# A change to a kernel

A Trainium2 kernel in Tile. Each change is traced through the code before it is run; then its result is given, and at the end why.

## The inputs

From the reference program:

~~~python
D_MODEL = 1024
BATCH = 1
SEQ = 256
DEPTH = 1
HEAD_DIM = 64
SWA_Q_HEADS = 8
SWA_KV_HEADS = 2
SWA_GROUP = SWA_Q_HEADS // SWA_KV_HEADS
WINDOW = 128
FOX_HEADS = 8
Q_BLOCK = 128
N_EXPERTS = 32
TOP_K = 4
D_FF = D_MODEL
SWIGLU_LIMIT = 7.0
SWIGLU_ALPHA = 1.702
EXPERT_BLOCK = 256
LN_EPS = 1e-5
DEEPNORM_ALPHA = (2.0 * DEPTH) ** 0.25
DEEPNORM_BETA = (8.0 * DEPTH) ** -0.25
SWA_Q_W = SWA_Q_HEADS * HEAD_DIM
SWA_KV_W = SWA_KV_HEADS * HEAD_DIM
FOX_W = FOX_HEADS * HEAD_DIM
IN_SPLITS = (SWA_Q_W, SWA_KV_W, SWA_KV_W, FOX_W, FOX_W, FOX_W, FOX_HEADS, D_MODEL, D_MODEL)
IN_WIDTH = sum(IN_SPLITS)
kernel_name = 'hybrid_swa_sink_fox_moe_deepnorm'
_drawn_inputs = setup_inputs
def setup_inputs(seed: int = 0) -> dict:
    key = jax.random.key(seed)
    ks = jax.random.split(key, 20)
    beta = DEEPNORM_BETA
    def dense(k, shape, fan_in, scale=1.0):
        return jax.random.normal(k, shape, jnp.float32) * (scale * fan_in ** -0.5)
    kin = jax.random.split(ks[0], len(IN_SPLITS))
    in_scales = (1.0, 1.0, beta, 1.0, 1.0, beta, 1.0, 1.0, 1.0)
    w_in = jnp.concatenate([dense(kin[i], (DEPTH, D_MODEL, w), D_MODEL, in_scales[i]) for i, w in enumerate(IN_SPLITS)], axis=-1)
    return {
        'x': jax.random.normal(ks[1], (BATCH, SEQ, D_MODEL), jnp.float32),
        'w_in': w_in,
        'b_forget': 2.0 + 4.0 * jax.random.uniform(ks[2], (DEPTH, FOX_HEADS), jnp.float32),
        'sink': 0.5 * jax.random.normal(ks[3], (DEPTH, SWA_KV_HEADS, SWA_GROUP), jnp.float32),
        'w_proj_swa': dense(ks[4], (DEPTH, SWA_Q_W, D_MODEL), SWA_Q_W, beta),
        'w_proj_fox': dense(ks[5], (DEPTH, FOX_W, D_MODEL), FOX_W, beta),
        'w_out': dense(ks[6], (DEPTH, D_MODEL, D_MODEL), D_MODEL, beta),
        'ln1_g': 1.0 + 0.02 * jax.random.normal(ks[7], (DEPTH, D_MODEL), jnp.float32),
        'ln1_b': 0.02 * jax.random.normal(ks[8], (DEPTH, D_MODEL), jnp.float32),
        'w_router': dense(ks[9], (DEPTH, D_MODEL, N_EXPERTS), D_MODEL),
        'b_router': 0.01 * jax.random.normal(ks[10], (DEPTH, N_EXPERTS), jnp.float32),
        'w_gate_up': dense(ks[11], (DEPTH, N_EXPERTS, D_MODEL, 2 * D_FF), D_MODEL, beta),
        'b_gate_up': 0.01 * jax.random.normal(ks[12], (DEPTH, N_EXPERTS, 2 * D_FF), jnp.float32),
        'w_down': dense(ks[13], (DEPTH, N_EXPERTS, D_FF, D_MODEL), D_FF, beta),
        'b_down': 0.01 * jax.random.normal(ks[14], (DEPTH, N_EXPERTS, D_MODEL), jnp.float32),
        'ln2_g': 1.0 + 0.02 * jax.random.normal(ks[15], (DEPTH, D_MODEL), jnp.float32),
        'ln2_b': 0.02 * jax.random.normal(ks[16], (DEPTH, D_MODEL), jnp.float32),
    }
def setup_inputs(seed=0):
    import zlib
    import numpy as np
    out = dict(_drawn_inputs(seed))
    spreads = {}
    factors = {'b_forget': 41.224,
     'sink': 24.195,
     'b_router': 6.54,
     'b_gate_up': 26.253,
     'b_down': 8.0,
     'ln2_g': 8.11,
     'ln2_b': 8.14}
    for name, (base, spread) in spreads.items():
        noise = np.random.default_rng([zlib.crc32(name.encode()), seed]).standard_normal(out[name].shape)
        drawn = base * np.exp(spread * noise) if base else spread * noise
        out[name] = __import__('jax').numpy.asarray(drawn.astype(out[name].dtype))
    for name, factor in factors.items():
        out[name] = (out[name] * factor).astype(out[name].dtype)
    return out
~~~

## The kernel

This version passes the check below. Parts that the changes do not touch are left out, as marked.

~~~python
import math
from contextlib import ExitStack
import numpy as np
import concourse.bass as bass
import concourse.tile as tile
from concourse import mybir
from concourse.bass import ds
F32 = mybir.dt.float32
F32R = mybir.dt.float32r
I32 = mybir.dt.int32
AF = mybir.ActivationFunctionType
OP = mybir.AluOpType
AX = mybir.AxisListType
ET = mybir.EngineType
PSUM = bass.MemoryType.PSUM
P = 128
D = 1024
T = 256
NE = 32
CAP = 64
NEXTRA = T // CAP - 1
NSLOT = 16
OVER = 12
REST = 10
SMALL = 20
EPS = 1e-5
ALPHA = 2.0 ** 0.25
BIG = 1.0e30
QA, KA, VA, QF, KF, VF, FL, GA, GF, WIN = 0, 512, 640, 768, 1280, 1792, 2304, 2312, 3336, 4360
def layer(tc, x, w_in, b_forget, sink, w_proj_swa, w_proj_fox, w_out, ln1_g, ln1_b, w_router, b_router,
          w_gate_up, b_gate_up, w_down, b_down, ln2_g, ln2_b, out):
    nc = tc.nc
    x, w_in, out = x[0], w_in[0], out[0]
    w_gate_up, w_down = w_gate_up[0], w_down[0]
    pe, act, dve, pool, sp = nc.tensor, nc.scalar, nc.vector, nc.gpsimd, nc.sync
    def row_bcast(ap, n):
        return bass.AP(tensor=ap.tensor, offset=ap.offset, ap=[[0, P], [1, n]])
    with ExitStack() as ctx:
        per = ctx.enter_context(tc.tile_pool(name="per", bufs=1))
        slot_of = [4, 5, 1, 0, 7, 8, 2, 3, 9, 6]
        small = ExitStack()
        slots = {i: small.enter_context(tc.tile_pool(name=f"slot{i}", bufs=1, side="right")) for i in reversed(slot_of)}
        ctx.enter_context(tc.manual_schedule())
        def slot_tile(i, dt=F32):
            return slots[i].tile([P, 4096], dt, name="w", tag="w")
        h_perm = per.tile([P, 2, 8, P], F32, name="h_perm")
        ident = per.tile([P, P], F32, name="ident")
        bT = per.tile([P, 8, 2, NE], F32, name="bT")
        iota_s = per.tile([P, CAP], F32, name="iota_s")
        posm = per.tile([P, 2, NE], F32, name="posm")
        gate = per.tile([P, 2, NE], F32, name="gate")
        novf = per.tile([1, 1], I32, name="novf")
        oexp = per.tile([1, NSLOT], I32, name="oexp")
        ooff = per.tile([P, NSLOT], F32, name="ooff")
        cnt = per.tile([P, NE], F32, name="cnt")
        ones = per.tile([P, P], F32, name="ones")
        eps = per.tile([P, 1], F32, name="eps")
        gcol = per.tile([P, 2, 8], F32, name="gcol")
        warm = per.tile([P, 1], F32, name="warm")
        tri = per.tile([P, P], F32, name="tri")
        alpha_i = per.tile([P, P], F32, name="alpha_i")
        top = per.tile([P, 2, 8], F32, name="top")
        mask = per.tile([P, 2, NE], F32, name="mask")
        sel = per.tile([P, 2, 4, NE], F32, name="sel")
        def carve(tl, state, shape):
            n = int(np.prod(shape))
            v = tl[:, state[0]:state[0] + n]
            state[0] += n
            assert state[0] <= 4096
            names = "abcd"[:len(shape)]
            if len(shape) > 1:
                v = v.rearrange("p (" + " ".join(names) + ") -> p " + " ".join(names),
                                **{k: s for k, s in zip(names, shape)})
            return v
        flip = [0]
        def evac(dst, src, scale=None):
            flip[0] ^= 1
            if flip[0]:
                act.activation(dst, src, AF.Copy, scale=1.0 if scale is None else scale)
            elif scale is None:
                dve.tensor_copy(dst, src)
            else:
                dve.tensor_scalar(dst, src, scale, None, op0=OP.mult)
        def table(func):
            act.activation(warm, eps, func)
        def split(hi, lo, src):
            act.activation(hi, src, AF.Copy)
            dve.tensor_tensor(lo, src, hi.bitcast(F32), op=OP.subtract)
        items = [("G", 0, q) for q in range(4)]
# ... lines 90 to 93 left out
        def fetch(kind, e, q, r, n=1):
            src, m = (w_gate_up, 2) if kind == "G" else (w_down, 4)
            src = src[e].rearrange("a (p c) n -> p (a c) n", c=8)[:, m * q:m * q + m * n, :]
            sp.dma_start(r.rearrange("p (c n) -> p c n", c=m * n), src)
        def fetch_last(k, r):
            src = w_down[NE - 1].rearrange("(p c) n -> p c n", c=8)[:, :, 512 * k:512 * k + 512]
            dst = r.rearrange("p (c n) -> p c n", c=8)
            cuts = (0, 2, 4, 6, 7, 8) if k else (0, 4, 6, 7, 8)
            for c0, c1 in zip(cuts, cuts[1:]):
                sp.dma_start(dst[:, c0:c1], src[:, c0:c1])
        def big_tile():
            return big[nxt[0] // 2 % 5].tile([P, 2 * 4096], F32, name="ww", tag="ww")
        def load_next(n=1):
            while n > 0 and nxt[0] < len(items):
                i = nxt[0]
                kind, e, q = items[i]
                if i < SMALL:
                    where[kind, e, q] = slot_tile(slot_of[i % 10])
                    fetch(kind, slice(e, e + 1), q, where[kind, e, q])
                    m = 1
                else:
                    if not big:
                        small.close()
                        for u in reversed(range(5)):
                            big.append(ctx.enter_context(tc.tile_pool(name=f"two{u}", bufs=1, side="right")))
                        big.reverse()
                    r = big_tile()
                    for a in range(2):
                        where[kind, e, q + a] = r[:, 4096 * a:4096 * a + 4096]
                    if i + 2 < len(items):
                        fetch(kind, slice(e, e + 1), q, r, 2)
                    else:
                        for k in range(2):
                            fetch_last(k, where[kind, e, k])
                    m = 2
                nxt[0] += m
                n -= m
# ... lines 131 to 145 left out
        with tc.tile_pool(name="hd", bufs=1) as hd:
            x_sb = hd.tile([P, 2, D], F32, name="x_sb")
            for t in range(2):
                sp.dma_start(x_sb[:, t], x[t * P:(t + 1) * P])
            wr = hd.tile([P, 8, NE], F32, name="wr")
            brt = hd.tile([P, NE], F32, name="brt")
            lnr = hd.tile([16, P], F32, name="lnr")
            SUBS = [[(KA, 128)], [(VA, 128), (FL, 8)], [(QA, 128), (QA + 256, 128)], [(QA + 128, 128), (QA + 384, 128)]]
# ... lines 154 to 156 left out
            def load_in(i):
                r = waits[i % 3 if i < 12 else i % 2]
                n = sum(m for _, m in SUBS[i])
                raws[i] = []
                o = 0
                for n0, m in SUBS[i]:
                    dst = r[:, 8 * o:8 * (o + m)].rearrange("p (c n) -> p c n", n=m)
                    sp.dma_start(dst, w_in_v[:, :, n0:n0 + m])
                    raws[i].append(dst)
                    o += m
            p2_ctx = ExitStack()
            with ExitStack() as at_ctx:
                at_pool = ExitStack()
                at = at_pool.enter_context(tc.tile_pool(name="at", bufs=1))
                pjp = at_ctx.enter_context(tc.tile_pool(name="pj", bufs=2, space=PSUM))
                scp = at_ctx.enter_context(tc.tile_pool(name="sc", bufs=3, space=PSUM))
                tpp = at_ctx.enter_context(tc.tile_pool(name="tp", bufs=3, space=PSUM))
                for i in range(3):
                    load_in(i)
                jp = kf[:, 0, :P].bitcast(I32)
                pool.iota(jp, pattern=[[1, P]], base=0, channel_multiplier=-1)
                dve.tensor_scalar(ident, jp, 0.0, None, op0=OP.is_equal)
                dve.tensor_scalar(alpha_i, ident, ALPHA, None, op0=OP.mult)
                pool.iota(iota_s, pattern=[[1, CAP]], base=1, channel_multiplier=0,
                          allow_small_or_imprecise_dtypes=True)
                dve.memset(eps, EPS)
                pool.memset(ones, 1.0)
                bfb = at.tile([P, 8], F32, name="bfb")
                sp.dma_start(bfb, row_bcast(b_forget, 8))
                snk = at.tile([P, 8], F32, name="snk")
                sp.dma_start(snk, row_bcast(sink, 8))
                dve.tensor_scalar(tri, jp, 0.0, None, op0=OP.is_ge)
                neg1 = at.tile([P, P], F32R, name="neg1")
                act.activation(neg1, ones, AF.Copy, scale=-1.0)
                odd = at.tile([P, 2], F32, name="odd")
                bgu = s8[:2 * NE, 0:1024]
                for k in range(2):
                    sp.dma_start(bgu[NE * k:NE * k + NE], b_gate_up[0][:, 1024 * k:1024 * k + 1024])
                v = at.tile([P, 2, 640], F32, name="v")
                cau = at.tile([P, 2, P], F32, name="cau")
                swa = at.tile([P, 3, P], F32, name="swa")
                dve.tensor_scalar(cau[:, 1], jp, 0.0, -BIG, op0=OP.is_gt, op1=OP.mult)
                dve.tensor_scalar(swa[:, 1], jp, 0.0, BIG, op0=OP.is_le, op1=OP.mult)
                tmp = cau[:, 0]
                dve.tensor_scalar(tmp, jp, -1.0, None, op0=OP.mult)
                for b in (0, 2):
                    dve.tensor_sub(swa[:, b], tmp, cau[:, 1])
                dve.scalar_tensor_tensor(swa[:, 1], tmp, float(P), swa[:, 1], op0=OP.add, op1=OP.add)
                dve.memset(cau[:, 0], 0.0)
                dve.tensor_reduce(odd[:, 0:1], ident[:, 1::2], axis=AX.X, op=OP.add)
                dve.tensor_reduce(odd[:, 1:2], ident[:, 0::2], axis=AX.X, op=OP.add)
                LF = at.tile([P, 2, 2, P], F32, name="S", bufs=2)
                pool.memset(LF, 0.0)
                x_v = x_sb.rearrange("p t (i c) -> p t c i", c=8)
                def turn_x(t, c0):
                    pt = (tpp if t else pjp).tile([P, 4, P], F32, name="tp" if t else "pj")
                    for c in range(4):
                        pe.transpose(pt[:, c, :], x_v[:, t, c0 + c, :], ident)
                    cs = slice(c0, c0 + 4)
                    split(xh[:, cs, t * P:(t + 1) * P], xl[:, cs, t * P:(t + 1) * P], pt)
                hls = {}
                def split_in(i, parts=(0, 1)):
                    if i >= len(SUBS):
                        return
                    n = sum(m for _, m in SUBS[i])
                    if i not in hls:
                        tl = slot_tile(1 + i % 3, F32R)
                        hls[i] = [tl[:, 8 * n * k:8 * n * (k + 1)].rearrange("p (c n) -> p c n", n=n) for k in (0, 1)]
                    for q in parts:
                        cs = slice(4 * q, 4 * q + 4)
                        for k, r in enumerate(raws[i]):
# ... lines 228 to 231 left out
                            else:
                                split(*[a[:, cs, 128 * k:128 * k + m] for a in hls[i]], r[:, cs])
                    if 1 in parts and i != 11:
                        nx = i + 3 if i < 11 else i + 2
                        if nx < len(SUBS):
                            load_in(nx)
                def projT(i, dst, scale=None):
                    hi, lo = hls[i]
                    n = hi.shape[2] // P
                    pt = pjp.tile([P, 2, T], F32, name="pj")
                    for j in range(n):
                        cs = slice(j * P, (j + 1) * P)
                        for c in range(8):
                            pe.matmul(pt[:, j, :], hi[:, c, cs], xh[:, c, :], start=c == 0, stop=False)
                            pe.matmul(pt[:, j, :], hi[:, c, cs], xl[:, c, :], start=False, stop=False)
                            pe.matmul(pt[:, j, :], lo[:, c, cs], xh[:, c, :], start=False, stop=c == 7)
                    evac(dst, pt if n > 1 else pt[:, 0], scale)
                def projN(i, dst):
                    hi, lo = hls[i]
                    n = hi.shape[2]
                    pt = pjp.tile([P, 2, 256], F32, name="pj")
                    for t in range(2):
                        ts = slice(t * P, (t + 1) * P)
                        for c in range(8):
                            pe.matmul(pt[:, t, :n], xh[:, c, ts], hi[:, c, :], start=c == 0 and t == 0, stop=False)
                            pe.matmul(pt[:, t, :n], xh[:, c, ts], lo[:, c, :], start=False, stop=False)
                            pe.matmul(pt[:, t, :n], xl[:, c, ts], hi[:, c, :], start=False, stop=c == 7 and t == 1)
                    for d, c0, c1 in dst:
                        evac(d, pt[:, :, c0:c1])
                fl = at.tile([P, 2, 8], F32, name="fl")
# ... lines 262 to 272 left out
                lf = at.tile([P, 2, 8], F32, name="lf")
                z, az, e1, u1, ln_u, d1, m1 = [at.tile([P, 2, 8], F32, name=f"lf{i}") for i in range(7)]
# ... lines 275 to 290 left out
                cum = at.tile([P, 2, 384], F32R, name="cum")
                cq = at.tile([P, 2, 8], F32, name="cq")
                def cums():
                    pt = tpp.tile([P, 2, T], F32, name="tp")
# ... lines 295 to 298 left out
                    hi = at.tile([P, 2, T], F32R, name="S", bufs=2)
                    act.activation(hi, pt, AF.Copy)
                    even = hi.bitcast(F32)
                    lo = at.tile([P, 2, T], F32, name="PT")
# ... lines 303 to 307 left out
                    pq = tpp.tile([P, 2, 8], F32, name="tp")
# ... lines 309 to 316 left out
                nsnk = at.tile([P, 8], F32, name="nsnk")
                dve.tensor_scalar(nsnk, snk, -1.0, None, op0=OP.mult)
                st, PTs = {}, {}
                PTb.append(at.tile([P, 2, 384], F32, name="PT"))
                def scores(i):
# ... lines 322 to 324 left out
                    sc = [scp.tile([P, 384], F32, name="sc") for _ in range(2)]
# ... lines 326 to 335 left out
                    S = at.tile([P, 2, 384], F32, name="S", bufs=2)
                    mx = at.tile([P, 2, 2], F32, name="mx", bufs=2)
                    sm = at.tile([P, 2, 2], F32, name="sm", bufs=2)
# ... lines 339 to 358 left out
                    if not fox:
                        es = at.tile([P, 2, 2], F32, name="es", bufs=2)
# ... lines 361 to 369 left out
                def transposes(i):
                    S, PT = st[i], PTb[i % 2]
                    for s in range(2):
                        pt = tpp.tile([P, 384], F32, name="tp")
                        for b in range(3):
                            pe.transpose(pt[:, b * P:(b + 1) * P], S[:, s, b * P:(b + 1) * P], ident)
                        act.activation(PT[:, s], pt, AF.Copy)
                    PTs[i] = PT
                def pv(i):
                    fox, j = divmod(i, 4)
                    PT = PTs[i]
                    yt = tpp.tile([P, T], F32, name="tp")
                    for b, (o0, o1, c0) in enumerate(((0, 256, 0), (128, 256, 256))):
                        for s in range(2):
                            vc = 128 + 64 * (2 * j + s) if fox else 64 * s
                            pe.matmul(yt[64 * s:64 * s + 64, o0:o1], v[:, b, vc:vc + 64],
                                      PT[:, s, c0:c0 + o1 - o0], start=b == 0, stop=b == 1)
                    split(yh[:, fox, j], yl[:, fox, j], yt)
                hl, more2 = {}, []
                def split_u(u):
                    if u >= 32:
                        return
                    w, k = divmod(u, 2)
                    src = wpa[:, w] if w < 4 else wpf[:, w - 4] if w < 8 else wo[(w - 8) // 4][:, w % 4]
                    if 4 < u < 9:
                        w_r = more[:, 1024 * (u - 5):1024 * (u - 4)].rearrange("p (k n) -> p k n", k=2)
                    elif u > 23 and u % 2 == 0:
                        if u == 24:
                            more2.append(slot_tile(9, F32R))
                        w_r = more2[0][:, 512 * (u - 24):512 * (u - 22)].rearrange("p (k n) -> p k n", k=2)
                    else:
                        w_r = p2.tile([P, 2, 512], F32R, name="w_r", bufs=5)
# ... lines 402 to 405 left out
                for i in range(10):
# ... lines 407 to 418 left out
                    if i == 0:
                        pt = tpp.tile([P, 8, 2 * NE], F32, name="tp")
                        for c in range(8):
                            pe.transpose(pt[:, c, :], bgu.rearrange("e (p c) -> e c p", c=8)[:, c, :],
                                         ident[:2 * NE, :2 * NE])
                        act.activation(bT.rearrange("p c k e -> p c (k e)"), pt, AF.Copy)
                        cums()
                        sp.dma_start(wr, w_router[0].rearrange("(c p) e -> p c e", c=8))
                        for k, g in enumerate((ln1_g, ln1_b)):
                            sp.dma_start(lnr[8 * k:8 * k + 8], g[0].rearrange("(c p) -> c p", c=8))
                            sp.dma_start(gcol[:, k], g[0].rearrange("(p c) -> p c", c=8))
                        sp.dma_start(brt, row_bcast(b_router, NE))
                        load_next(2)
                    if i == 7:
                        wpa, wpf = [slot_tile(n).rearrange("p (u n) -> p u n", n=D) for n in (1, 0)]
                        wps = w_proj_swa[0].rearrange("(k j p) n -> k p j n", k=2, p=64)
                        for k in range(2):
                            sp.dma_start(wpa[64 * k:64 * k + 64], wps[k])
                        sp.dma_start(wpf, w_proj_fox[0].rearrange("(j p) n -> p j n", p=P))
                    if i > 7:
                        if i == 8:
                            wo = [slot_tile(2 + k).rearrange("p (u n) -> p u n", n=D) for k in range(2)]
                        sp.dma_start(wo[i - 8], w_out[0].rearrange("(k c p) n -> k p c n", p=P, k=2)[i - 8])
                    if i == 8:
                        at_pool.close()
                        p2 = p2_ctx.enter_context(tc.tile_pool(name="p2", bufs=1))
# ... lines 445 to 452 left out
            xp = ctx.enter_context(tc.tile_pool(name="xp", bufs=2, space=PSUM))
            gp = ctx.enter_context(tc.tile_pool(name="gp", bufs=2, space=PSUM))
            accp = ctx.enter_context(tc.tile_pool(name="acc", bufs=1, space=PSUM))
            def acc_tiles():
                return [[accp.tile([P, 512], F32, name=f"acc{t}{k}") for k in range(2)] for t in range(2)]
            wb = hd.tile([P, 8, NE], F32, name="wb")
            gnat = hd.tile([P, 2, 8], F32, name="gnat")
            sums = hd.tile([P, 2, NE], F32, name="sums")
            lower = acc_tiles()
            banks = {(0, n0): lower[n0 // 2][n0 % 2] for n0 in range(4)}
            for i in range(2):
                banks[1, i] = gp.tile([P, 512], F32, name="G")
                banks[1, 2 + i] = xp.tile([P, 512], F32, name="X")
            def mix_lo(n0):
                ns = slice(2 * n0, 2 * n0 + 2)
                dve.tensor_tensor(xl[:, ns], raw_f[:, ns], xh[:, ns].bitcast(F32), op=OP.subtract)
            for n, u in enumerate((*range(13), 14, 13, 15)):
                br, j, half = u // 8, u % 8 // 2, u % 2
                hi, lo = hl[u]
                for n0 in (2 * half, 2 * half + 1):
                    pt = banks[br, n0].rearrange("p (i t) -> p i t", t=T)
                    for i in range(2):
                        cs = slice((2 * (n0 % 2) + i) * P, (2 * (n0 % 2) + i + 1) * P)
                        pe.matmul(pt[:, i, :], hi[:, cs], yh[:, br, j, :], start=j == 0 and i == 0, stop=False)
                        pe.matmul(pt[:, i, :], hi[:, cs], yl[:, br, j, :], start=False, stop=False)
                        pe.matmul(pt[:, i, :], lo[:, cs], yh[:, br, j, :], start=False, stop=j == 3 and i == 1)
                    if j == 3:
                        ns = slice(2 * n0, 2 * n0 + 2)
                        if br == 0:
                            dve.tensor_mul(raw_a[:, ns], raw_a[:, ns], pt)
                        else:
                            dve.tensor_mul(raw_f[:, ns], raw_f[:, ns], pt)
                            dve.tensor_add(raw_f[:, ns], raw_f[:, ns], raw_a[:, ns])
                            act.activation(xh[:, ns], raw_f[:, ns], AF.Copy)
                            if n0:
                                mix_lo(n0 - 1)
# ... lines 489 to 495 left out
            mv = hd.tile([P, 2, 2], F32, name="mv")
            stt = [hd.tile([P, 2, 6], F32, name=f"stt{t}") for t in range(2)]
            rs = hd.tile([P, 2], F32, name="rs")
            nm = hd.tile([P, 2], F32, name="nm")
            OH0 = hd.tile([P, 2, 2, CAP], F32, name="OH0")
            tix = hd.tile([P, 2, 8], mybir.dt.uint32, name="tix")
            iota_e = hd.tile([P, NE], F32, name="iota_e")
            lgN = hd.tile([P, 2, NE], F32, name="lgN")
            shf = hd.tile([P, 2, NE], F32, name="shf")
            pool.iota(iota_e, pattern=[[1, NE]], base=0, channel_multiplier=0, allow_small_or_imprecise_dtypes=True)
            def out_proj(c, t, k):
                ts = slice(t * P, (t + 1) * P)
                hi, lo = hl[16 + 2 * c + k]
                for a, w in ((xh, hi), (xh, lo), (xl, hi)):
                    pe.matmul(po[t][k], a[:, c, ts], w, start=c == 0 and a is xh and w is hi, stop=c == 7 and a is xl)
            def residual(t, k):
                ks = slice(512 * k, 512 * k + 512)
                dve.scalar_tensor_tensor(r[:, t, ks], r[:, t, ks], ALPHA, po[t][k], op0=OP.mult, op1=OP.add)
                dve.bn_stats(stt[t][:, k], r[:, t, ks])
                if k:
                    dve.bn_aggr(mv[:, t], stt[t])
                    act.activation(rs[:, t:t + 1], mv[:, t, 1:2], AF.Sqrt, bias=eps)
            def shift(t):
                dve.reciprocal(rs[:, t:t + 1], rs[:, t:t + 1])
                dve.scalar_tensor_tensor(nm[:, t:t + 1], mv[:, t, 0:1], -1.0, rs[:, t:t + 1], op0=OP.mult, op1=OP.mult)
                dve.scalar_tensor_tensor(shf[:, t], sums[:, 0], nm[:, t:t + 1], sums[:, 1], op0=OP.mult, op1=OP.add)
            def normed(t):
                for k in range(2):
                    act.activation(h_perm[:, t].rearrange("p c i -> p i c")[:, 64 * k:64 * k + 64],
                                   r[:, t, 512 * k:512 * k + 512].rearrange("p (i c) -> p i c", c=8),
                                   AF.Identity, bias=nm[:, t:t + 1], scale=rs[:, t:t + 1])
            hT = {}
            def turn(t, k, eng):
                pt = gp.tile([P, 4, P], F32, name="G")
                for c in range(4):
                    pe.transpose(pt[:, c, :], r[:, t, (4 * k + c) * P:(4 * k + c + 1) * P], ident)
                hT[t, k] = p2.tile([P, 4, P], F32, name="hT", bufs=2)
                if eng is act:
                    act.activation(hT[t, k], pt, AF.Copy)
                else:
                    dve.tensor_copy(hT[t, k], pt)
            lg = {}
            def logits(t, k):
                if k == 0:
                    lg[t] = accp.tile([P, NE], F32, name="acc00")
                for c in range(4):
                    pe.matmul(lg[t], hT[t, k][:, c, :], wr[:, 4 * k + c, :], start=k + c == 0, stop=k == 1 and c == 3)
            def choice(t):
                dve.scalar_tensor_tensor(lgN[:, t], lg[t], rs[:, t:t + 1], shf[:, t], op0=OP.mult, op1=OP.add)
                dve.max(top[:, t], lgN[:, t])
                dve.max_index(tix[:, t], top[:, t], lgN[:, t])
                shp = [P, 4, NE]
                dve.tensor_tensor(sel[:, t], iota_e[:, None, :].to_broadcast(shp),
                                  tix[:, t, :4, None].to_broadcast(shp), op=OP.is_equal)
                dve.tensor_reduce(mask[:, t], sel[:, t].rearrange("p k e -> p e k"), axis=AX.X, op=OP.add)
            def positions(t):
                pt = accp.tile([P, NE], F32, name="acc01")
                if t:
                    pe.matmul(pt, ones, mask[:, 0], start=True, stop=False)
                pe.matmul(pt, tri, mask[:, t], start=not t, stop=True)
                dve.tensor_mul(posm[:, t], pt, mask[:, t])
                dve.tensor_tensor(OH0[:, t], iota_s[:, None, :].to_broadcast([P, 2, CAP]),
                                  posm[:, t, 0:2, None].to_broadcast([P, 2, CAP]), op=OP.is_equal)
            def gather0(t, h):
                for c in range(4):
                    pe.matmul(pg[h][:, c, :], h_perm[:, t, 4 * h + c, :], OH0[:, t].rearrange("p a s -> p (a s)"),
                              start=t == 0 and c == 0, stop=t == 1 and c == 3)
            for c in range(4):
# ... lines 564 to 567 left out
                if c == 0:
                    pt = gp.tile([P, 16], F32, name="G")
                    pe.transpose(pt, lnr, ident[:16, :16])
                    act.activation(gnat.rearrange("p k c -> p (k c)"), pt, AF.Copy)
                    dve.tensor_tensor(wb, wr, gnat[:, 1, :, None].to_broadcast([P, 8, NE]), op=OP.mult)
                    dve.tensor_tensor(wr, wr, gnat[:, 0, :, None].to_broadcast([P, 8, NE]), op=OP.mult)
                    for k, w in enumerate((wr, wb)):
                        dve.tensor_reduce(sums[:, k], w.rearrange("p c e -> p e c"), axis=AX.X, op=OP.add)
                if c == 2:
                    pt = gp.tile([P, 2 * NE], F32, name="G")
                    pe.matmul(pt, ones, sums.rearrange("p k e -> p (k e)"), start=True, stop=True)
                    act.activation(sums.rearrange("p k e -> p (k e)"), pt, AF.Copy)
                    dve.tensor_add(sums[:, 1], sums[:, 1], brt)
            for c in range(4, 8):
# ... lines 582 to 605 left out
            pg = [xp.tile([P, 4, 2 * CAP], F32, name="X") for _ in range(2)]
# ... lines 607 to 616 left out
            positions(1)
            gather0(1, 0)
            gather0(1, 1)
            acc = acc_tiles()
            p2_ctx.close()
        with tc.tile_pool(name="mo", bufs=1) as mo:
            ln1 = [mo.tile([P, D], F32, name="rows"), mo.tile([P, D], F32, name="G_sb")]
            act.dma_start(ln1[0], row_bcast(ln1_g, D))
            act.dma_start(ln1[1], row_bcast(ln1_b, D))
            for _ in range(2):
                mo.tile([P, 4, 2, CAP], F32, name="tb", bufs=2)
            xTs, GTs, aTs, Ds = {}, {}, {}, {}
            NB = NEXTRA * NE
            lst = mo.tile([P, 2, NSLOT], F32, name="lst")
            def overflow_list():
                w = mo.tile([P, 5, NB], F32, name="aT", bufs=2)
                incl, ovf, hit, num = w[:, 0], w[:, 1], w[:, 2], w[:, 3:5]
                nth = mo.tile([P, 1], F32, name="nth")
                found = mo.tile([P, 2], F32, name="found")
                pool.iota(nth, pattern=[[0, 1]], base=1, channel_multiplier=1, allow_small_or_imprecise_dtypes=True)
                pool.iota(num[:, 0], pattern=[[0, NEXTRA], [1, NE]], base=0, channel_multiplier=0,
                          allow_small_or_imprecise_dtypes=True)
                pool.iota(num[:, 1], pattern=[[CAP, NEXTRA], [0, NE]], base=CAP, channel_multiplier=0,
                          allow_small_or_imprecise_dtypes=True)
                for b in range(NEXTRA):
                    dve.tensor_scalar(ovf[:, NE * b:NE * b + NE], cnt, float(CAP * (b + 1)), None, op0=OP.is_gt)
                dve.tensor_tensor_scan(incl, ones[:, :NB], ovf, 0.0, op0=OP.mult, op1=OP.add)
                dve.tensor_copy(novf, incl[0:1, NB - 1:NB])
                dve.scalar_tensor_tensor(hit, incl, nth, ovf, op0=OP.is_equal, op1=OP.mult)
                dve.tensor_mul(num, num, hit[:, None, :].to_broadcast([P, 2, NB]))
                dve.tensor_reduce(found, num, axis=AX.X, op=OP.add)
                shp = [P, 2, NSLOT]
                dve.tensor_tensor(lst, ident[:, None, :NSLOT].to_broadcast(shp), found[:, :, None].to_broadcast(shp),
                                  op=OP.mult)
            def overflow_offsets():
                pt = xp.tile([P, 2, NSLOT], F32, name="X")
                pe.matmul(pt, ones, lst, start=True, stop=True)
                dve.tensor_copy(oexp, pt[0:1, 0])
                act.activation(ooff, pt[:, 1], AF.Copy)
            def onehot(g):
                OH = mo.tile([P, 2, 2, CAP], F32, name="OH")
                shp = [P, 2, 2, CAP]
                dve.tensor_tensor(OH, iota_s[:, None, None, :].to_broadcast(shp),
                                  posm[:, :, 2 * g:2 * g + 2, None].to_broadcast(shp), op=OP.is_equal)
                return OH
            def gather(g, OH, c0):
                if c0 == 0:
                    xTs[g] = mo.tile([P, 8, 2, CAP], F32, name="xTe", bufs=2)
                pt = xp.tile([P, 4, 2 * CAP], F32, name="X")
                for c in range(4):
                    for t in range(2):
                        pe.matmul(pt[:, c, :], h_perm[:, t, c0 + c, :], OH[:, t].rearrange("p a s -> p (a s)"),
                                  start=t == 0, stop=t == 1)
                dve.tensor_copy(xTs[g][:, c0:c0 + 4].rearrange("p c a s -> p c (a s)"), pt)
            def weighted(pos, gcol):
                OHg = mo.tile([P, 2, 2, CAP], F32, name="OHg")
                for t in range(2):
                    dve.tensor_scalar(OHg[:, t], iota_s[:, None, :].to_broadcast([P, 2, CAP]), pos[:, t],
                                      gcol[:, t], op0=OP.is_equal, op1=OP.mult)
                return OHg
            def paired(e):
                OHg = mo.tile([P, 2, 2, CAP], F32, name="OHg")
                for i in range(2):
                    for t in range(2):
                        dve.tensor_scalar(OHg[:, t, i], iota_s, posm[:, t, e + i:e + i + 1], gate[:, t, e + i:e + i + 1],
                                          op0=OP.is_equal, op1=OP.mult)
                return OHg
            def scatter(OHg):
                GT = mo.tile([P, T], F32, name="GT", bufs=2)
                pt = xp.tile([P, T], F32, name="X")
                for t in range(2):
                    pe.transpose(pt[:, t * P:(t + 1) * P], OHg[:, t].rearrange("p k s -> p (k s)"), ident)
                act.activation(GT, pt, AF.Copy)
                return GT
            def up_proj(xT_e, weights):
                G = [gp.tile([P, 512], F32, name="G") for _ in range(2)]
                for c in range(8):
                    if c % 2 == 0:
                        w = weights("G", c // 2).rearrange("p (c n) -> p c n", c=2)
                    for hf in range(2):
                        for k in range(2):
                            n0 = k * 1024 + hf * 512
                            pe.matmul(G[hf][64 * k:64 * k + 64, :], xT_e[:, c, :], w[:, c % 2, n0:n0 + 512],
                                      start=c == 0, stop=c == 7)
                G_sb = mo.tile([P, 8, P], F32, name="G_sb")
                for hf in range(2):
                    dst = G_sb.rearrange("q c p -> q p c")[:, 64 * hf:64 * hf + 64]
                    src = G[hf].rearrange("q (p c) -> q p c", c=8)
                    if hf:
                        dve.tensor_copy(dst, src)
                    else:
                        act.activation(dst, src, AF.Copy)
                return G_sb
            def swiglu(G_sb, bias):
                aT = mo.tile([P, 8, CAP], F32, name="aT", bufs=2)
                for c0 in (0, 4):
                    pt = xp.tile([P, 4, 2, CAP], F32, name="X")
                    for c in range(4):
                        pe.transpose(pt[:, c].rearrange("p k s -> p (k s)"), G_sb[:, c0 + c, :], ident)
                    tb = mo.tile([P, 4, 2, CAP], F32, name="tb", bufs=2)
                    sg = mo.tile([P, 4, CAP], F32, name="sg", bufs=2)
                    dve.tensor_tensor(tb, pt, bias[:, c0:c0 + 4, :, None].to_broadcast([P, 4, 2, CAP]), op=OP.add)
                    dve.tensor_scalar(tb, tb, 7.0, None, op0=OP.min)
                    act.activation(sg, tb[:, :, 0, :], AF.Sigmoid, scale=1.702)
                    dve.tensor_scalar(tb[:, :, 1, :], tb[:, :, 1, :], -7.0, 1.0, op0=OP.max, op1=OP.add)
                    dve.tensor_mul(tb[:, :, 1, :], tb[:, :, 1, :], tb[:, :, 0, :])
                    dve.tensor_mul(aT[:, c0:c0 + 4], tb[:, :, 1, :], sg)
                return aT
            def down(aT, weights):
                pt = xp.tile([P, 512], F32, name="X")
                for c in range(8):
                    if c % 4 == 0:
                        w = weights("D", c // 4).rearrange("p (c n) -> p c n", c=4)
                    for k in range(2):
                        pe.matmul(pt[64 * k:64 * k + 64, :], aT[:, c, :], w[:, c % 4, k * 512:(k + 1) * 512],
                                  start=c == 0, stop=c == 7)
                return pt
            def halves(pt):
                D_sb = mo.tile([P, 512], F32, name="D_sb")
                act.activation(D_sb[:, :256], pt[:, :256], AF.Copy)
                dve.tensor_copy(D_sb[:, 256:], pt[:, 256:])
                return D_sb
            def stacked(dst, pt):
                n = dst.shape[1] // 2
                act.activation(dst[:, :n], pt[0][:64, :n], AF.Copy)
                dve.tensor_copy(dst[:, n:], pt[1][64:, :n])
            def combine(GT, D_sb, first=False):
                for t in range(2):
                    for k in range(2):
                        r = slice(64 * k, 64 * k + 64)
                        pe.matmul(acc[t][k], GT[r, t * P:(t + 1) * P], D_sb[r, :], start=first, stop=False)
            def overflow():
                w2 = big_tile()
                ws = [w2[:, 4096 * i:4096 * i + 4096] for i in range(2)]
                with tc.For_i(0, n_ov, 1) as i:
                    e = nc.values_load(oexp[0:1, ds(i, 1)], engines=(ET.SP, ET.DVE), min_val=0, max_val=NE - 1)
                    def weights(kind, q):
                        fetch(kind, ds(e, 1), q, ws[q % 2])
                        return ws[q % 2]
                    pos = mo.tile([P, 2, 1], F32, name="opos")
                    gcol = mo.tile([P, 2, 1], F32, name="ogate")
                    bcol = mo.tile([P, 8, 2], F32, name="obias")
                    dve.tensor_tensor(pos, posm[:, :, ds(e, 1)], ooff[:, None, ds(i, 1)].to_broadcast([P, 2, 1]),
                                      op=OP.subtract)
                    dve.tensor_copy(gcol, gate[:, :, ds(e, 1)])
                    dve.tensor_copy(bcol[:, :, :, None], bT[:, :, :, ds(e, 1)])
                    OH = mo.tile([P, 2, CAP], F32, name="sg", bufs=2)
                    xT_e = mo.tile([P, 8, P], F32, name="G_sb")[:, :, :CAP]
                    for t in range(2):
                        dve.tensor_scalar(OH[:, t], iota_s, pos[:, t], None, op0=OP.is_equal)
                    pt = xp.tile([P, 8, CAP], F32, name="X")
                    for c in range(8):
                        for t in range(2):
                            pe.matmul(pt[:, c, :], h_perm[:, t, c, :], OH[:, t], start=t == 0, stop=t == 1)
                    dve.tensor_copy(xT_e, pt)
                    aT = swiglu(up_proj(xT_e, weights), bcol)
                    GT = scatter(weighted(pos, gcol))
                    combine(GT, halves(down(aT, weights)))
            def ln2_rows(rows):
                gb = h_perm.rearrange("p t c i -> p t (c i)")
                for a in range(2):
                    for k in range(2):
                        cs = slice(512 * k, 512 * k + 512)
                        pt = xp.tile([P, 512], F32, name="X")
                        pe.matmul(pt, ones[NE * a:NE * a + 1, :], rows[NE * a:NE * a + 1, cs], start=True, stop=True)
                        act.activation(gb[:, a, cs], pt, AF.Copy)
                return gb
            xTs[0] = mo.tile([P, 8, 2, CAP], F32, name="xTe", bufs=2)
            for c in range(8):
                dst, src = xTs[0][:, c].rearrange("p a s -> p (a s)"), pg[c // 4][:, c % 4]
                if c < 4:
                    dve.tensor_scalar(dst, src, gcol[:, 0, c:c + 1], gcol[:, 1, c:c + 1], op0=OP.mult, op1=OP.add)
                else:
                    act.activation(dst, src, AF.Identity, scale=gcol[:, 0, c:c + 1], bias=gcol[:, 1, c:c + 1])
            gx = mo.tile([P, 2, 4], F32, name="gx")
            gs = mo.tile([P, 2], F32, name="gs")
# ... lines 793 to 797 left out
            for t in range(2):
                dve.tensor_scalar(gx[:, t], gx[:, t], gs[:, t:t + 1], None, op0=OP.mult)
                dve.tensor_mul(sel[:, t], sel[:, t], gx[:, t, :, None].to_broadcast([P, 4, NE]))
                dve.tensor_reduce(gate[:, t], sel[:, t].rearrange("p k e -> p e k"), axis=AX.X, op=OP.add)
            for a, op in ((0, OP.mult), (1, OP.add)):
                for t in range(2):
                    dve.tensor_tensor(h_perm[:, t], h_perm[:, t], ln1[a].rearrange("p (i c) -> p c i", c=8), op=op)
            b_dn = mo.tile([NE, D], F32, name="rows")
            act.dma_start(b_dn, b_down[0])
            last = NE - 1
            hv = h_perm.rearrange("p t c i -> p t i c")
            for e in range(NE):
                g = e // 2
                if e < last - 1:
                    OHg = weighted(posm[:, :, e:e + 1], gate[:, :, e:e + 1])
                if e % 2 == 0 and e + 2 <= last:
                    OH = onehot(g + 1)
                if e == last - 1:
                    GTs[e] = scatter(paired(e))
                    gb = ln2_rows(rows)
                G_sb = up_proj(xTs[g][:, :, e % 2, :], lambda kind, q: where[kind, e, q])
                load_next({2: 0, 3: 10, OVER: 2}.get(e, 4))
                if e == REST:
                    pt = xp.tile([P, T], F32, name="X")
                    for t in range(2):
                        pe.transpose(pt[:NE, t * P:(t + 1) * P], gate[:, t], ident)
                    gateT = mo.tile([NE, T], F32, name="sg", bufs=2)
                    act.activation(gateT, pt[:NE], AF.Copy)
                    for t in range(2):
                        for k in range(2):
                            pe.matmul(acc[t][k], alpha_i, hv[:, t, 64 * k:64 * k + 64, :], start=False, stop=False)
                    for t in range(2):
                        for k in range(2):
                            pe.matmul(acc[t][k], gateT[:, t * P:(t + 1) * P], b_dn[:, k * 512:(k + 1) * 512],
                                      start=False, stop=False)
                    rows = mo.tile([NE + 1, D], F32, name="rows")
                    act.dma_start(rows[0:1], ln2_g)
                    act.dma_start(rows[NE:], ln2_b)
                if e < last - 1:
                    GTs[e] = scatter(OHg)
                if 2 * (g + 1) <= last:
                    gather(g + 1, OH, 4 * (e % 2))
                if e == last - 1:
                    pair = mo.tile([P, D], F32, name="rows")
                aTs[e] = swiglu(G_sb, bT[:, :, :, e])
                if e == last:
                    table(AF.Sqrt)
                if e:
                    pt = down(aTs[e - 1], lambda kind, q: where[kind, e - 1, q])
                    load_next(0 if e == 2 else 2)
                    if e < last:
                        combine(GTs[e - 1], halves(pt), e == 1)
                    else:
                        stacked(pair[:64], [pt, pt])
                if e == 0:
                    pt = xp.tile([P, NE], F32, name="X")
                    for t in range(2):
                        pe.matmul(pt, ones, mask[:, t], start=t == 0, stop=t == 1)
                    act.activation(cnt, pt, AF.Copy)
                    overflow_list()
                if e == OVER:
                    overflow_offsets()
                    n_ov = nc.values_load(novf, min_val=0, max_val=NSLOT - 1)
                    with tc.If(n_ov > 0):
                        overflow()
                    load_next(2)
            y = big_tile()[:, :2 * D].rearrange("p (t n) -> p t n", t=2)
            mv = mo.tile([P, 2, 2], F32, name="mv2")
            rs = mo.tile([P, 2], F32, name="rs2")
            nm = mo.tile([P, 1], F32, name="nm2")
            stt = mo.tile([P, 2, 2, 6], F32, name="stt2")
            cs = [slice(512 * k, 512 * k + 512) for k in range(2)]
            def stats(t, k):
                dve.bn_stats(stt[:, t, k], acc[t][k])
                if k == 1:
                    dve.bn_aggr(mv[:, t], stt[:, t])
                    act.activation(rs[:, t:t + 1], mv[:, t, 1:2], AF.Sqrt, bias=eps)
            def half_down(k, pt, c0, c1):
                w = where["D", last, k].rearrange("p (c n) -> p c n", c=8)
                for c in range(c0, c1):
                    for j in range(2):
                        pe.matmul(pt[j][64 * j:64 * j + 64, :256], aTs[last][:, c, :], w[:, c, 256 * j:256 * j + 256],
                                  start=c == 0, stop=c == 7)
                if c1 == 8:
                    stacked(pair[64:, 512 * k:512 * k + 512], pt)
            def pair_combine(k):
                for t in range(2):
                    pe.matmul(acc[t][k], GTs[last - 1][:, t * P:(t + 1) * P], pair[:, 512 * k:512 * k + 512],
                              start=False, stop=True)
            half_down(0, [gp.tile([P, 512], F32, name="G") for _ in range(2)], 0, 8)
            pt = [xp.tile([P, 512], F32, name="X") for _ in range(2)]
# ... lines 889 to 894 left out
            def scaled(t, k):
                dve.scalar_tensor_tensor(y[:, t, cs[k]], acc[t][k], mv[:, t, 0:1], gb[:, 0, cs[k]],
                                         op0=OP.subtract, op1=OP.mult)
            def shifted(t, k):
                dve.scalar_tensor_tensor(y[:, t, cs[k]], y[:, t, cs[k]], rs[:, t:t + 1], gb[:, 1, cs[k]],
                                         op0=OP.mult, op1=OP.add)
                sp.dma_start(out[t * P:(t + 1) * P, cs[k]], y[:, t, cs[k]])
            stats(0, 1)
            stats(1, 1)
            dve.reciprocal(rs[:, 0:1], rs[:, 0:1])
            dve.scalar_tensor_tensor(nm, mv[:, 0, 0:1], -1.0, rs[:, 0:1], op0=OP.mult, op1=OP.mult)
            act.activation(y[:, 0, cs[1]], acc[0][1], AF.Identity, bias=nm, scale=rs[:, 0:1])
            for a, op in ((0, OP.mult), (1, OP.add)):
                pool.tensor_tensor(y[:, 0, cs[1]], y[:, 0, cs[1]], gb[:, a, cs[1]], op=op)
            scaled(0, 0)
            dve.reciprocal(rs[:, 1:2], rs[:, 1:2])
# ... lines 911 to 915 left out
_INS = ['x', 'w_in', 'b_forget', 'sink', 'w_proj_swa', 'w_proj_fox', 'w_out', 'ln1_g', 'ln1_b', 'w_router', 'b_router',
        'w_gate_up', 'b_gate_up', 'w_down', 'b_down', 'ln2_g', 'ln2_b']
_OUTS = [((1, T, D), 'float32')]
def kernel(**inputs):
# ... lines 920 to 926 left out
    for name in _INS:
        a = _np.ascontiguousarray(inputs[name])
        arrays[f"in_{name}_dram"] = a
        args.append(nc.dram_tensor(f"in_{name}_dram", a.shape, _mybir.dt.from_np(a.dtype), kind="ExternalInput").ap())
    for i, (shape, dtype) in enumerate(_OUTS):
        dt = _mybir.dt.from_np(_np.dtype(dtype))
        args.append(nc.dram_tensor(f"out_{i}_dram", shape, dt, kind="ExternalOutput").ap())
# ... lines 934 to 938 left out
~~~

## The check

Each version is built for the chip and then run in the instruction-level simulator with its race detector on. The run must end, and the outputs must be finite and agree with the reference within bounds. A version can fail by a data race, a semaphore race, a deadlock, NaN or inf, wrong values, a read of memory that it has not written, or a refusal by the build. The simulator fills memory that was never written with NaN and refuses most reads of bytes that still belong to an earlier tile. Tile gives a tile its slot at its first write; tiles of one tag take their slots in the order in which the code first writes them, while other ready work may be reordered; a deadlock over slots is found when the kernel is built.

## Change 1, to the kernel above

~~~diff
--- before.py
+++ after.py
@@ -58,7 +58,7 @@
         gcol = per.tile([P, 2, 8], F32, name="gcol")
         warm = per.tile([P, 1], F32, name="warm")
         tri = per.tile([P, P], F32, name="tri")
-        alpha_i = per.tile([P, P], F32, name="alpha_i")
+        gb = per.tile([P, 2, D], F32, name="gb")
         top = per.tile([P, 2, 8], F32, name="top")
         mask = per.tile([P, 2, NE], F32, name="mask")
         sel = per.tile([P, 2, 4, NE], F32, name="sel")
@@ -176,7 +176,6 @@
                 jp = kf[:, 0, :P].bitcast(I32)
                 pool.iota(jp, pattern=[[1, P]], base=0, channel_multiplier=-1)
                 dve.tensor_scalar(ident, jp, 0.0, None, op0=OP.is_equal)
-                dve.tensor_scalar(alpha_i, ident, ALPHA, None, op0=OP.mult)
                 pool.iota(iota_s, pattern=[[1, CAP]], base=1, channel_multiplier=0,
                           allow_small_or_imprecise_dtypes=True)
                 dve.memset(eps, EPS)
@@ -428,6 +427,8 @@
                             sp.dma_start(lnr[8 * k:8 * k + 8], g[0].rearrange("(c p) -> c p", c=8))
                             sp.dma_start(gcol[:, k], g[0].rearrange("(p c) -> p c", c=8))
                         sp.dma_start(brt, row_bcast(b_router, NE))
+                        sp.dma_start(gb[:, 0], row_bcast(ln1_g, D))
+                        sp.dma_start(gb[:, 1], row_bcast(ln1_b, D))
                         load_next(2)
                     if i == 7:
                         wpa, wpf = [slot_tile(n).rearrange("p (u n) -> p u n", n=D) for n in (1, 0)]
@@ -620,9 +621,9 @@
             acc = acc_tiles()
             p2_ctx.close()
         with tc.tile_pool(name="mo", bufs=1) as mo:
-            ln1 = [mo.tile([P, D], F32, name="rows"), mo.tile([P, D], F32, name="G_sb")]
-            act.dma_start(ln1[0], row_bcast(ln1_g, D))
-            act.dma_start(ln1[1], row_bcast(ln1_b, D))
+            b_dn = mo.tile([NE, D], F32, name="rows")
+            act.dma_start(b_dn, b_down[0])
+            mo.tile([P, 8, P], F32, name="G_sb")
             for _ in range(2):
                 mo.tile([P, 4, 2, CAP], F32, name="tb", bufs=2)
             xTs, GTs, aTs, Ds = {}, {}, {}, {}
@@ -740,11 +741,11 @@
                 n = dst.shape[1] // 2
                 act.activation(dst[:, :n], pt[0][:64, :n], AF.Copy)
                 dve.tensor_copy(dst[:, n:], pt[1][64:, :n])
-            def combine(GT, D_sb, first=False):
+            def combine(GT, D_sb):
                 for t in range(2):
                     for k in range(2):
                         r = slice(64 * k, 64 * k + 64)
-                        pe.matmul(acc[t][k], GT[r, t * P:(t + 1) * P], D_sb[r, :], start=first, stop=False)
+                        pe.matmul(acc[t][k], GT[r, t * P:(t + 1) * P], D_sb[r, :], start=False, stop=False)
             def overflow():
                 w2 = big_tile()
                 ws = [w2[:, 4096 * i:4096 * i + 4096] for i in range(2)]
@@ -773,14 +774,12 @@
                     GT = scatter(weighted(pos, gcol))
                     combine(GT, halves(down(aT, weights)))
             def ln2_rows(rows):
-                gb = h_perm.rearrange("p t c i -> p t (c i)")
                 for a in range(2):
                     for k in range(2):
                         cs = slice(512 * k, 512 * k + 512)
                         pt = xp.tile([P, 512], F32, name="X")
                         pe.matmul(pt, ones[NE * a:NE * a + 1, :], rows[NE * a:NE * a + 1, cs], start=True, stop=True)
                         act.activation(gb[:, a, cs], pt, AF.Copy)
-                return gb
             xTs[0] = mo.tile([P, 8, 2, CAP], F32, name="xTe", bufs=2)
             for c in range(8):
                 dst, src = xTs[0][:, c].rearrange("p a s -> p (a s)"), pg[c // 4][:, c % 4]
@@ -801,11 +800,13 @@
                 dve.tensor_reduce(gate[:, t], sel[:, t].rearrange("p k e -> p e k"), axis=AX.X, op=OP.add)
             for a, op in ((0, OP.mult), (1, OP.add)):
                 for t in range(2):
-                    dve.tensor_tensor(h_perm[:, t], h_perm[:, t], ln1[a].rearrange("p (i c) -> p c i", c=8), op=op)
-            b_dn = mo.tile([NE, D], F32, name="rows")
-            act.dma_start(b_dn, b_down[0])
+                    dve.tensor_tensor(h_perm[:, t], h_perm[:, t], gb[:, a].rearrange("p (i c) -> p c i", c=8), op=op)
+            hv = h_perm.rearrange("p t c i -> p t i c")
+            for t in range(2):
+                for k in range(2):
+                    act.activation(acc[t][k].rearrange("p (i c) -> p i c", c=8), hv[:, t, 64 * k:64 * k + 64], AF.Copy,
+                                   scale=ALPHA)
             last = NE - 1
-            hv = h_perm.rearrange("p t c i -> p t i c")
             for e in range(NE):
                 g = e // 2
                 if e < last - 1:
@@ -814,18 +815,18 @@
                     OH = onehot(g + 1)
                 if e == last - 1:
                     GTs[e] = scatter(paired(e))
-                    gb = ln2_rows(rows)
                 G_sb = up_proj(xTs[g][:, :, e % 2, :], lambda kind, q: where[kind, e, q])
                 load_next({2: 0, 3: 10, OVER: 2}.get(e, 4))
+                if e > 1:
+                    combine(GTs[e - 2], Ds[e - 2])
+                if e == REST + 1:
+                    ln2_rows(rows)
                 if e == REST:
                     pt = xp.tile([P, T], F32, name="X")
                     for t in range(2):
                         pe.transpose(pt[:NE, t * P:(t + 1) * P], gate[:, t], ident)
                     gateT = mo.tile([NE, T], F32, name="sg", bufs=2)
                     act.activation(gateT, pt[:NE], AF.Copy)
-                    for t in range(2):
-                        for k in range(2):
-                            pe.matmul(acc[t][k], alpha_i, hv[:, t, 64 * k:64 * k + 64, :], start=False, stop=False)
                     for t in range(2):
                         for k in range(2):
                             pe.matmul(acc[t][k], gateT[:, t * P:(t + 1) * P], b_dn[:, k * 512:(k + 1) * 512],
@@ -846,7 +847,7 @@
                     pt = down(aTs[e - 1], lambda kind, q: where[kind, e - 1, q])
                     load_next(0 if e == 2 else 2)
                     if e < last:
-                        combine(GTs[e - 1], halves(pt), e == 1)
+                        Ds[e - 1] = halves(pt)
                     else:
                         stacked(pair[:64], [pt, pt])
                 if e == 0:
~~~

### Trace

1. The diff, hunk by hunk.
 - `per`: `alpha_i` [P,P] leaves, `gb` [P,2,D] arrives.
 - The `alpha_i` write on VectorE leaves.
 - At `i == 0`: two sync-queue DMAs broadcast `ln1_g` and `ln1_b` into `gb`.
 - `mo`: `ln1` tiles leave tags `rows` and `G_sb`. `b_dn` becomes first under `rows`, and an unwritten `G_sb` tile is named.
 - `combine`: parameter `first` leaves, so every matmul has `start=False`.
 - `ln2_rows`: writes the `per` tile `gb` instead of a view of `h_perm`.
 - Normalisation reads `gb`. ScalarE writes `ALPHA * h` into the four `acc` banks.
 - Loop: `combine(GTs[e - 2], Ds[e - 2])` at trip e, `ln2_rows` at trip 11, identity matmuls removed.
 - `Ds[e - 1] = halves(pt)` replaces the immediate combine. Tags `D_sb` (one slot) and `GT` (two) are concerned.

2. `gb`: who writes before the read? `sp.dma_start(gb[:, 0], row_bcast(ln1_g, D))` and its partner fill all 2 x 1024 columns on 128 partitions. The read is `gb[:, a].rearrange("p (i c) -> p c i", c=8)`, same name, after the head. Every byte is written, and Tile orders the DMA before the read. In `ln2_rows`, ScalarE rewrites `gb` at trip 11 after those reads, and `scaled` and `shifted` read it at the end. Closed.

3. Space: does the larger `per` fit? `gb` costs 2 * 1024 * 4 = 8192 bytes per partition and `alpha_i` gave 512, so growth is 7680. In the expert loop `per`, the right-side pools and `mo` are all open; `hd` has closed.
 - Right side: ten slots of 4096 fp32, or five `ww` tiles of 8192 fp32. Either is 163840 bytes.
 - `per` after the change: h_perm 8192, gb 8192, bT 2048, sel 1024, ident 512, ones 512, tri 512, iota_s 256, posm 256, gate 256, mask 256. These make 22016. The small ones (cnt 128, oexp 64, ooff 64, gcol 64, top 64, and novf, eps, warm) add about 480 with 32-byte rounding. About 22496.
 - `mo`: rows 4096, G_sb 4096, tb 2 x 2048, aT 2 x 2048, xTe 2 x 4096, OH 1024, OHg 1024, GT 2 x 1024, sg 2 x 1024, D_sb 2048. These make 32768. lst 128 and the small ones add roughly 550. About 33300.

4. The total is 163840 + 22496 + 33300 = about 219600 bytes. The Trainium skill's SBUF page gives 224 KiB active per partition and about 208 KiB usable after the 16 KiB descriptor scratch, that is 212992. The new sum is over by about 6.6 KB. The passing version is 7680 lower, about 211960, which fits with roughly 1 KB to spare, so the same count agrees with the passing build. Left-out lines can only add tiles to these pools.

5. Could removed tiles give the growth back? `ln1` used tags `rows` and `G_sb`, and both tags survive: `b_dn` is [NE, D] and still takes 4096 bytes on all partitions, and the unwritten `G_sb` name is reused by `up_proj` at [P, 8, P]. `ln2_rows` formerly used `h_perm`, which stays because gathers still read it. No byte in `mo` is returned. The sum stands.

6. Could the right-side pools be smaller then? `small.close()` precedes opening `two0` to `two4`, which take 5 x 32768 = 163840. Before that, the slots occupy the same amount. Since `mo` opens with either set present, there is no relief.

7. PSUM seed: do the `acc` banks accumulate onto it? `positions(1)` uses tag `acc01`: its first matmul has `start=True` on 32 columns, the second writes the same 32. By the Trainium skill's PSUM page, such a start clears the bits of the whole bank in the written quadrants, and ScalarE writes do not set bits. `acc = acc_tiles()` then takes that bank as `acc[0][1]`. ScalarE writes 512 columns, and the first `combine` at e = 2 has `start=False`. Columns 0 to 31 add; columns 32 to 511 overwrite, and `ALPHA * h` is lost there. `acc00`, last used by `lg`, has the same shape of problem. If the kernel were to run on a chip, the output would be wrong.

8. Slots under `D_sb` and `GT`: trips by hand.
 - e = 1: `Ds[0]` is written. e = 2: `combine(GTs[0], Ds[0])`, then `GTs[2]` and `Ds[1]`. This fits.
 - e = 12: `combine(GTs[10], Ds[10])`, then `GTs[12]`, then `Ds[11]`. Live: `GTs[11]`, `GTs[12]`, `Ds[11]`, so both `GT` slots and the one `D_sb` slot are taken.
 - At the same trip `overflow()` calls `scatter` (a third `GT`) and `halves` (a second `D_sb`). Their releases need `combine(GTs[11], Ds[11])` at e = 13, after the `If`, whose body is scheduled as one unit.
 
 This is a slot cycle on the printed order, unless the scheduler lifts that combine above the `If`.
 - e = 30: `GTs[30] = scatter(paired(e))` comes before `combine(GTs[28], ...)`, with 28 and 29 live. That combine does not depend on `GTs[30]`, so it can run and free the slot.

9. Remaining places. `rows` has one slot: `b_dn` is last read at trip 10 by the bias matmuls, `rows` is read by `ln2_rows` at 11, and `pair` is written at 31. The order holds. The ScalarE seed writes fp32 to PSUM, which the engine may do; the views are 64 x 8 on both sides.

10. Weighing. Three faults stand: the bit state in step 7 shows only in a run, the slot cycle in step 8 appears when the scheduler places the `If`, and the space excess is a property of the pools alone. The excess of some 6.6 KB has no offset and is met while building. The forecast is a build refusal for lack of SBUF space, with the slot deadlock next and the lost seed behind it.

Verdict before the run: the build refuses it (chance of passing: 3 in 100).

### Result

The version deadlocked.

~~~text
DeadlockException: Deadlock detected!
Tile GT_3908 (needed by I-3784, BassTileConditionalBlock from kernel.py::862) is waiting for a slot of tag 'GT' (without tag= or offset=, a tile's tag is its name) of pool 'mo' (bufs=2); all of that tag's slots are held by GT_3589, GT_3701.
If the tiles on a line above must be live at the same time, raise bufs= for their tag or give some of them another tag.
  line 935, in kernel: with _tile.TileContext(nc) as tc:
~~~

## Trying a fix

Step 8 found it: at trip `OVER` the `If` block, I-3784, needs GT_3908 while GT_3589 and GT_3701, both `GT` slots, await later combines. Its trip 30 shortage needs the same early combine. Step 7's lost seed needs written-bits across all `acc` columns.

~~~diff
--- before.py
+++ after.py
@@ -805,4 +805,5 @@
             for t in range(2):
                 for k in range(2):
+                    pe.matmul(acc[t][k], ident, gb[:, t, 512 * k:512 * k + 512], start=True, stop=False)
                     act.activation(acc[t][k].rearrange("p (i c) -> p i c", c=8), hv[:, t, 64 * k:64 * k + 64], AF.Copy,
                                    scale=ALPHA)
@@ -818,5 +819,5 @@
                 G_sb = up_proj(xTs[g][:, :, e % 2, :], lambda kind, q: where[kind, e, q])
                 load_next({2: 0, 3: 10, OVER: 2}.get(e, 4))
-                if e > 1:
+                if e > 1 and e - 1 not in (OVER, last - 2):
                     combine(GTs[e - 2], Ds[e - 2])
                 if e == REST + 1:
@@ -849,4 +850,6 @@
                     if e < last:
                         Ds[e - 1] = halves(pt)
+                        if e in (OVER, last - 2):
+                            combine(GTs[e - 1], Ds[e - 1])
                     else:
                         stacked(pair[:64], [pt, pt])
~~~

Combining experts 11 and 28 one trip early leaves one `GT` slot and `D_sb` free for the `If`, and two `GT` tiles at trip 30. Each expert is still added once. The identity matmul sets the bits of 512 columns before ScalarE replaces its data, so later matmuls add to the seed. No SBUF tile is added. The space excess counted in step 3 and step 4 did not show in this message, but remains the main risk. Chance of passing: 77 in 100.

The patched version passed the check.

The run confirms that the patched version builds, fits SBUF and gives right values; it was not run on a chip. The patch cures the cycle for the check, giving up the delayed combine at trips 12 and 29. "Its trip 30 shortage needs the same early combine" is false: at trip 30 the combine of `GTs[28]` needs nothing that `GTs[30]` makes, so it can run and free the slot. The message names the `If` block alone. The early combine at trip 29 adds more order than the code calls for. No run tested the seed matmul alone.

## Why change 1 failed

A block that is scheduled as one unit must find its slots free before it starts, so the release of a slot that it needs must not depend on an instruction that has to come after it. The message gives the block, the tag and the two holders; that they are `GTs[11]` and `GTs[12]`, and what would release them, comes from the code. The combine of trip 13 stays behind the block because it and the one in `overflow()` both accumulate into `acc`. Before the change the combine of `GTs[11]` ran in trip 12, ahead of the `If`.

The seed follows a second rule, from the Trainium skill's PSUM page: a matmul without a start adds only where the written-bit is set, and a ScalarE write sets none. In the kernel above, `first` made the first combine start each bank, and the `alpha_i` matmuls added the residual later. The patched version sets the bits of all 512 columns before ScalarE writes. No run showed a failure from the seed.

On a chip. The build stops while the instructions are being ordered, so no program exists and nothing reaches a chip.

The trace in hindsight. Step 8 found the cycle, but left it open with "unless the scheduler lifts that combine above the `If`". The `acc` writes in `overflow()`, `combine(GT, halves(down(aT, weights)))`, already ruled that out.

Step 10 went wrong by ranking space first. Step 4 took 212992 bytes as the builder's limit. The arithmetic of the tiles gives about 219600 bytes, and the patched version, which adds no SBUF tile, builds with that sum. So the roughly 208 KiB of the skill page was not the limit of this build; 224 KiB is 229376 bytes, which the sum does not exceed. "Over by about 6.6 KB" therefore does not hold, and the forecast of the try kept the same mistake as its main risk.

Step 7's loss of the `ALPHA * h` seed was never run: the failing version stopped in the build, and the patched version sets the bits first. At trip 30, step 8 rightly said that the combine does not depend on `GTs[30]`; the try took it for a shortage that had to be mended.

To carry over. When a consumer is moved a trip later, count the live tiles of each tag at every conditional block that takes a slot of that tag, and check whether the releasing instruction has to come after the block, for instance through an accumulator that both write or through the written order that `manual_schedule` keeps on an engine, and so cannot move ahead of it.
